# A change to a kernel

A Trainium2 kernel in raw Bass. Each change is traced through the code before it is run; then its result is given, and at the end why.

## The inputs

From the reference program:

~~~python
D_MODEL = 1024
BATCH = 1
SEQ = 1024
DEPTH = 1
DEC_BATCH = 8
DEC_SEQ = 1
PAST_LEN = 8192
PAGE_SIZE = 128
D_MIX = 2 * D_MODEL
D_SSD = D_MIX // 2
SSD_HEAD_DIM = 64
SSD_HEADS = D_SSD // SSD_HEAD_DIM
SSD_STATE = 128
SSD_GROUPS = 2
CONV_K = 4
SSD_CONV_DIM = D_SSD + 2 * SSD_GROUPS * SSD_STATE
D_MLSTM = D_MIX - D_SSD
MLSTM_HEADS = 4
MLSTM_DK = D_MLSTM // MLSTM_HEADS
MLSTM_DV = D_MLSTM // MLSTM_HEADS
CHUNK = 128
PEER_HEADS = 8
PEER_NKEYS = 128
PEER_EXPERTS = PEER_NKEYS * PEER_NKEYS
PEER_DKEY = 256
PEER_TOPK = 16
PEER_BLOCK = 256
ALPHA = (2.0 * DEPTH) ** 0.25
BETA = (8.0 * DEPTH) ** -0.25
LN_EPS = 1e-5
IN_SPLITS = (D_SSD, SSD_CONV_DIM, SSD_HEADS, D_MLSTM, D_MLSTM, D_MLSTM, MLSTM_HEADS, MLSTM_HEADS)
IN_COLS = sum(IN_SPLITS)
kernel_name = 'hybrid_ssd_mlstm_peer_step'
~~~

The reference program's inputs, by name, type and shape:

~~~text
x_prompt: float32 [1, 1024, 1024]
x_sample: float32 [8, 1, 1024]
state_ssd: float32 [1, 8, 16, 64, 128]
state_ssd_conv: float32 [1, 8, 3, 1536]
state_mlstm_c: float32 [1, 8, 4, 256, 256]
state_mlstm_n: float32 [1, 8, 4, 256]
state_mlstm_m: float32 [1, 8, 4]
state_mlstm_conv: float32 [1, 8, 3, 1024]
w_in: float32 [1, 1024, 5656]
conv_ssd_w: float32 [1, 4, 1536]
conv_ssd_b: float32 [1, 1536]
dt_bias: float32 [1, 16]
a_log: float32 [1, 16]
d_skip: float32 [1, 16]
ssd_norm_g: float32 [1, 1024]
conv_m_w: float32 [1, 4, 1024]
conv_m_b: float32 [1, 1024]
w_mq: float32 [1, 4, 256, 256]
w_mk: float32 [1, 4, 256, 256]
b_igate: float32 [1, 4]
b_fgate: float32 [1, 4]
mlstm_norm_g: float32 [1, 4, 256]
w_out: float32 [1, 2048, 1024]
ln1_g: float32 [1, 1024]
ln1_b: float32 [1, 1024]
peer_wq: float32 [1, 1024, 2048]
peer_keys: float32 [1, 8, 2, 128, 128]
peer_u: float32 [1, 16384, 1024]
peer_v: float32 [1, 16384, 1024]
ln2_g: float32 [1, 1024]
ln2_b: float32 [1, 1024]
~~~

## The kernel

This version passes the check below. Parts that the changes do not touch are left out, as marked.

~~~python
import concourse.bass as bass
from concourse import mybir
from concourse.alu_op_type import AluOpType as ALU
from contextlib import ExitStack
import numpy as np
P = 128
D = 1024
KD = D // P
SEQ = 1024
CH = 128
NCH = SEQ // CH
NSMP = 8
NTOK = SEQ + NSMP
NPAD = SEQ + CH
NH, HD, NST, NG = 16, 64, 128, 2
MH, DK = 4, 256
KT = DK // P
NCT = 20
BT0, CT0, UT0 = 8, 10, 12
PH, NK, TOPK = 8, 128, 16
NE = NK * NK
NHC = 2 * PH
# ... lines 23 to 25 left out
TN = NTOK // 3
ALPHA = 2.0 ** 0.25
# ... lines 28 to 33 stand in the diff
    def __init__(self, eng, sem, base=0, plain=None):
        self.eng, self.sem, self.base, self.plain, self.n = eng, sem, base, plain, 0
    def link(self, ins):
        ins.then_inc(self.sem, 1)
        self.n += 1
        self.eng.wait_ge(self.sem, self.base + self.n)
# ... lines 40 to 42 left out
def steps(eng, n, first=0):
# ... lines 44 to 53 left out
def free(eng, sem, value):
    if not isinstance(value, int) or value > 0:
        eng.wait_ge(sem, value)
def build(nc, a, o):
    f32, f32r = mybir.dt.float32, mybir.dt.float32r
    ACT = mybir.ActivationFunctionType
    def dram(name, shape, dt=f32):
        return nc.dram_tensor(name, shape, dt).ap()
    cht_d = dram("cht_d", (NCH, P, NCT, CH))
    chs_d = dram("chs_d", (P, NCT, NSMP))
    tok_d = dram("tok_d", (6, NTOK, 512))
    rows_d = dram("rows_d", (NCH, NROW, CH))
    rows_s_d = dram("rows_s_d", (NROW, NSMP))
    wp_d = dram("wp_d", (NHC, P, KD, NK))
    mixt_d = dram("mixt_d", (NPAD // CH, P, 16, CH))
    bc_d = dram("bc_d", (NSMP, 4, P))
    ych_d = dram("ych_d", (P, 8, NSMP))
    top = ExitStack()
    with top:
# ... lines 73 to 80 left out
        PB = top.enter_context(nc.psum_tensor("PB", [P, 8, 512], f32))
        ident = top.enter_context(nc.sbuf_tensor("ident", [P, P], f32))
        def two(b):
            return PB[:, b:b + 2, :].rearrange("p a n -> p (a n)")
        s_pre = nc.alloc_semaphore(name="scan_preloaded")
        with ExitStack() as ctx:
            def sb(name, shape, dt=f32):
                return ctx.enter_context(nc.sbuf_tensor(name, shape, dt))
            with ExitStack() as early:
                def sbe(name, shape):
                    return early.enter_context(nc.sbuf_tensor(name, shape, f32))
# ... lines 92 to 101 left out
            with ExitStack() as tok:
                def sbt(name, shape, dt=f32):
                    return tok.enter_context(nc.sbuf_tensor(name, shape, dt))
# ... lines 105 to 464 left out
                    def split(parts, src, half, done, n):
                        pool.sem_inc(s_go, 1)
                        nc.gpsimd.tensor_copy(parts[0][:, :, :], src).then_inc(half, 1)
                        pool.wait_ge(half, n)
                        nc.gpsimd.tensor_tensor(parts[1][:, :, :], src, parts[0][:, :, :].bitcast(f32), ALU.subtract).then_inc(done, 1)
# ... lines 470 to 582 left out
        end_phase()
# ... lines 584 to 598 stand in the diff
    B = NSMP
    def sb(name, shape, dt=f32):
        return ctx.enter_context(nc.sbuf_tensor(name, shape, dt))
    def sb2(name, shape):
        return [sb(f"{name}{q}", shape) for q in range(2)]
    wmq, wmk, rb, cht, rows_all = pre
    rows = rows_all[0:NROW, :]
# ... lines 606 to 612 stand in the diff
    def heads(ap, n):
        return ap.rearrange("p (h n) -> p h n", n=n)
    def wide(ap, n):
        return ap.unsqueeze(2).to_broadcast([ap.shape[0], ap.shape[1], n])
    gs, gm, dsk = sb("gs", [P, D]), sb("gm", [P, D]), sb("dsk", [P, NH])
    maskp, onec = sb("maskp", [P, CH]), sb("onec", [P, 1])
    zo = sb("zo", [P, 4, 512])
# ... lines 620 to 625 left out
    xtok, xdt, xdec, dx = (sb(n, [P, D]) for n in ("xtok", "xdt", "xdec", "dx"))
    kw = sb("kw", [P, D])
    hT, cst, nst = sb("hT", [P, D]), sb("cst", [P, MH * KT, DK + 1]), sb("nst", [P, MH * KT])
    ysb, yst, sq, og = (sb(n, [P, D]) for n in ("ysb", "yst", "sq", "og"))
    nx, num = sb("nx", [P, MH, DK + 1]), sb("num", [P, MH, DK + 1])
# ... lines 631 to 638 stand in the diff
    cs, vb = [cs0, sb("cs1", [P, MH * KT, DK])], [vb0, sb("vb1", [P, D])]
# ... lines 640 to 657 stand in the diff
    DVE_LINKS = 9
    def gate_y(ch, r, z, y):
        ch.link(V.tensor_tensor(y, y, z, ALU.mult))
        V.tensor_tensor_reduce(out=sq[0:r, :], in0=y, in1=y, scale=1.0 / D, scalar=EPS,
                               op0=ALU.mult, op1=ALU.add, accum_out=rs[0:r, 0:1])
# ... lines 663 to 667 left out
    def head_out(dve, ch, r, em, n, y, num, qn, den, og, meanwhile=None):
# ... lines 669 to 689 left out
        V.tensor_tensor(heads(mix[0:r, D:2 * D], DK), num[:, :, 0:DK], heads(og, DK), ALU.mult).then_inc(s["dve_mix"], 1)
    def root(act, r, n):
        act.wait_ge(s["dve_var"], n + 1)
        S.activation(rs[0:r, :], rs[0:r, :], ACT.Ln).then_inc(s["act_ln"], 1)
        act.wait_ge(s["act_ln"], n + 1)
        S.activation(rs[0:r, :], rs[0:r, :], ACT.Exp, scale=-0.5).then_inc(s["act_rs"], 1)
    def mix_transposes(pe, r, n):
        pe.wait_ge(s["dve_mix"], n + 1)
        for j in range(16):
            last = T.transpose(PB[:, 4 + j // 4, (j % 4) * CH:(j % 4) * CH + r], mix[0:r, j * P:(j + 1) * P], ident[0:r, 0:r])
        last.then_inc(s["pe_tr"], 1)
# ... lines 701 to 719 stand in the diff
        @block.sync
        def _(sp):
            for i, q in pairs():
# ... lines 723 to 734 left out
                else:
                    sp.dma_start(rb[:, :, :].rearrange("p r t -> p (r t)"), rows_d[i, 0:R_DT, :].rearrange("r t -> (r t)").partition_broadcast(P)).then_inc(s["rb"], 16)
# ... lines 737 to 743 stand in the diff
                    sp.dma_start(dsk[:, :], a["d_skip"].partition_broadcast(P)).then_inc(s["w"], 16)
# ... lines 745 to 747 left out
                if i == 0:
                    sp.dma_start(chs[:, :, :], chs_d[:, UT0:NCT, :]).then_inc(ss["ld"], 16)
# ... lines 750 to 757 stand in the diff
                sp.dma_start(vb[q][:, :].rearrange("p (j n) -> p j n", j=2),
                             tok_d[2:4, bass.ds(i + SEQ, 1), :].rearrange("j b n -> (j b) n").partition_broadcast(P)).then_inc(s_in[q], 16)
                free(sp, s["dve_mix"], i)
                sp.sem_inc(s["passed"], 1)
# ... lines 762 to 768 left out
            sp.wait_ge(ss["outer"], NCH - 1)
# ... lines 770 to 795 stand in the diff
                            last = T.matmul(PB[32 * h:32 * h + B, bank, 0:DK], chs[:, h * KT + k, :], w[:, h, k, :],
                                            start=k == 0, stop=k == KT - 1, tile_position=(0, 32 * h))
                last.then_inc(ss["qk"], 1)
            def sample_turn():
                pe.wait_ge(ss["qkr"], 1)
                for w in range(2):
# ... lines 802 to 813 stand in the diff
                free(pe, s["dve_c1"], i)
                pe.wait_ge(s["rows"], 16 * (i + 1))
                pe.sem_inc(s["passed"], 1)
# ... lines 817 to 838 left out
                pe.sem_inc(s["passed"], 1)
# ... lines 840 to 854 left out
                for h in range(NH):
                    last = T.matmul(two(0)[:, h * HD:(h + 1) * HD], L[:, h, :], xdt[:, h * HD:(h + 1) * HD], start=True, stop=True)
# ... lines 857 to 862 stand in the diff
                pe.wait_ge(s["dve_att"], i + 1)
                if i:
# ... lines 865 to 870 stand in the diff
                last.then_inc(s["pe_hn"], 1)
                pe.wait_ge(s["dve_y"], i + 1)
# ... lines 873 to 878 stand in the diff
# ... lines 879 to 889 left out
                pe.wait_ge(s["dve_num"], i + 1)
# ... lines 891 to 929 stand in the diff
                for h in range(MH):
                    last = S.copy(qkr[32 * h:32 * h + B, :, :], PB[32 * h:32 * h + B, 6:8, 0:DK])
                last.then_inc(ss["qkr"], 1)
                act.wait_ge(ss["qkt"], 1)
                def turned(w):
# ... lines 935 to 947 stand in the diff
# ... lines 948 to 982 left out
                else:
# ... lines 984 to 991 stand in the diff
# ... lines 992 to 997 left out
                    for k in range(KT):
# ... lines 999 to 1028 stand in the diff
            pool.wait_ge(s["mask"], 1)
# ... lines 1030 to 1032 left out
            for i, q in pairs():
# ... lines 1034 to 1042 left out
                G.tensor_tensor(heads(dx[:, :], HD), heads(xtok[:, :], HD), wide(dsk[:, :], HD), ALU.mult).then_inc(s["pool_dx"], 1)
                pool.wait_ge(s["act_small"], i + 1)
                free(pool, s["pe_hn"], i)
                G.tensor_tensor(heads(xdec[:, :], HD), heads(xdt[:, :], HD), wide(e_de[q][:, :], HD), ALU.mult).then_inc(s["pool_xdec"], 1)
                pool.wait_ge(s["zo"], 32 * (i + 1))
                free(pool, s["dve_mix"], i)
# ... lines 1049 to 1070 stand in the diff
                V.tensor_tensor(pr[:, :, :], ns[:, :, :], qs, ALU.mult).then_inc(ss["cur"], 1)
                dve.wait_ge(ss["cur"], 1)
# ... lines 1073 to 1078 stand in the diff
                dve.wait_ge(s["act_xt"], i + 1)
                free(dve, s["pe_y"], i)
                free(dve, s["pool_xdec"], i)
                V.tensor_tensor(heads(xdt[:, :], HD), heads(xtok[:, :], HD), wide(cols[q][:, R_DT:R_DT + NH], HD), ALU.mult).then_inc(s["dve_xdt"], 1)
# ... lines 1083 to 1092 left out
                V.tensor_tensor(L[:, NH:NH + MH, :], L[:, NH:NH + MH, :], heads(PB[:, 2, :], CH), ALU.mult).then_inc(s["dve_att"], 1)
                if i == 0:
# ... lines 1095 to 1103 stand in the diff
                dve.wait_ge(s["pe_hn"], i + 1)
                V.tensor_tensor(hT[:, :], hT[:, :], two(6), ALU.add).then_inc(s["dve_h"], 1)
# ... lines 1106 to 1110 left out
                dve.wait_ge(s["act_nx"], i + 1)
# ... lines 1112 to 1117 stand in the diff
                    last.then_inc(s["dve_" + done], 1)
                dve.wait_ge(s["dve_num"], i + 1)
# ... lines 1120 to 1138 stand in the diff
    ORDER = (0, 1, 5, 6, 2, 7, 3, 4, 8)
# ... lines 1140 to 1151 left out
    def dram(name, shape, dt=f32):
        return nc.dram_tensor(name, shape, dt).ap()
# ... lines 1154 to 1186 left out
    with ExitStack() as ctx:
        def sb(name, shape, dt=f32):
            return ctx.enter_context(nc.sbuf_tensor(name, shape, dt))
        with ExitStack() as first:
            first.enter_context(nc.sbuf_tensor("wo_hold", [P, 16, D], f32))
            wp = first.enter_context(nc.sbuf_tensor("wp", [P, NHC, KD, NK], f32))
        with ExitStack() as second:
            def sb2(name, shape):
                return second.enter_context(nc.sbuf_tensor(name, shape, f32))
# ... lines 1196 to 1215 left out
        wd, hg = sb("wd", [P, 2, TD]), sb("hg", [P, 2, TD])
# ... lines 1217 to 1226 stand in the diff
        pos = sb("pos", [P, PH, TOPK], u32)
        pa = sb("pa", [P, PH, TOPK], u32)
        paf = (pos[:, :, :].bitcast(f32), pa[:, :, :].bitcast(f32))
        iof = sb("iof", [P, P])
        iou = work[:, 0:P].bitcast(mybir.dt.int32)
        starts = sb("starts", [P, TOPK])
        io = iof[:, 0:TOPK]
        ones4 = sb("ones4", [P, TOPK], u32)
        res = sb("res", [P, 4, PH, TOPK])
        topv = res[:, 0, :, :]
        res_ix = res[:, 3, :, :].rearrange("p h k -> p (h k)").bitcast(u32)
        exf = sb("exf", [P, PH, TOPK])
        sg = sb("sg", [P, PH])
        st6, mv = sb("st6", [P, 2, 6]), sb("mv1", [P, 2])
        ub, vbf = sb("ub", [P, NB, D]), sb("vbf", [P, NB, D])
        gix = [sb(f"gix{n}", [P, 2, PH, TOPK]) for n in range(2)]
        gixv = [sb(f"gixv{n}", [P, HK], u32)[:, :] for n in range(2)]
        hid, wg, wgv = sb("hid", [P, 2, TOPK]), sb("wg", [P, 2, TOPK]), sb("wgv", [P, 2, TOPK])
        dg, fold = sb("dg", [P, 2, 2, 64]), sb("fold", [P, 64])
        x1g_a, acc_a = sb("x1g", [P, D]), sb("acc", [P, D])
# ... lines 1247 to 1265 left out
        s_mt = [sem(f"mixt{n}") for n in range(2)]
# ... lines 1267 to 1281 left out
        with nc.Block() as block:
# ... lines 1283 to 1290 stand in the diff
                    if p == 1:
                        sp.wait_ge(s["x1c"], 1)
                    free(sp, s["x1t"], p)
                    free(sp, s["x1st"], 16 * (p - 1))
                    sp.dma_start(x1[:, :], a["x_tok"][tok(ORDER[p]), :]).then_inc(s["xr"], 16)
                def wide(dst, name, done):
                    sp.dma_start(dst, a[name].partition_broadcast(P)).then_inc(done, 16)
# ... lines 1298 to 1351 left out
                def load_xs(n):
# ... lines 1353 to 1368 stand in the diff
                    q, at = background(t)
# ... lines 1370 to 1478 left out
                    pool.sem_inc(s["passed"], 1)
# ... lines 1480 to 1491 left out
                    pool.sem_inc(s["passed"], 1)
# ... lines 1493 to 1508 left out
                        pool.sem_inc(s["passed"], 1)
# ... lines 1510 to 1512 left out
                    pool.sem_inc(s["passed"], 1)
                    gather(vbf[:, b, :], "peer_v", ixs[:, b:b + 1], s_vs[b])
            @block.vector
            def _(dve):
                ch = Chain(dve, c_p, 0, s["passed"])
                def norm1(p, step):
                    if step == 0:
                        dve.wait_ge(s["mixg"], 4 * p + 1)
                        dve.wait_ge(s["xr"], 16 * (p + 1))
                        V.scalar_tensor_tensor(x1[:, :], x1[:, :], ALPHA, two(2), ALU.mult, ALU.add).then_inc(s["stt"], 1)
                        dve.wait_ge(s["stt"], p + 1)
                    elif step == 1:
                        V.bn_stats(st6[:, 0, :], x1[:, 0:512])
                        ch.link_plain(V.bn_stats(st6[:, 1, :], x1[:, 512:D]))
                    elif step == 2:
                        ch.link(V.bn_aggr(mv[:, :], st6[:, :, :]))
                        V.tensor_scalar(mv[:, 1:2], mv[:, 1:2], EPS, None, ALU.add).then_inc(s["var"], 1)
                    elif step == 3:
                        dve.wait_ge(s["sq"], p + 1)
                        ch.link(V.reciprocal(mv[:, 1:2], mv[:, 1:2]))
                    elif step == 4:
                        dve.wait_ge(s["gl1"], 16)
                        V.scalar_tensor_tensor(x1[:, :], x1[:, :], mv[:, 0:1], gb1[:, :], ALU.subtract, ALU.mult).then_inc(s["mulg"], 1)
                        dve.wait_ge(s["mulg"], p + 1)
                    else:
                        dve.wait_ge(s["gl2"], 16)
                        V.scalar_tensor_tensor(x1[:, :], x1[:, :], mv[:, 1:2], gb2[:, :], ALU.mult, ALU.add).then_inc(s["x1"], 1)
# ... lines 1540 to 1545 left out
                    dve.sem_inc(s["passed"], 1)
# ... lines 1547 to 1638 left out
                        V.tensor_scalar(mv7[:, 1:2], mv7[:, 1:2], EPS, None, ALU.add).then_inc(s["yvar"], 1)
# ... lines 1640 to 1652 left out
                        V.scalar_tensor_tensor(acc[r], x1g[r], ALPHA, two(0), ALU.mult, ALU.add).then_inc(s["ysum"], 1)
                    else:
                        V.tensor_tensor(acc[r], acc[r], two(0), ALU.add).then_inc(s["ysum"], 1)
# ... lines 1656 to 1673 left out
                def u_low(b, x):
# ... lines 1675 to 1680 stand in the diff
                V.memset(ones4[:, :], TOPK - 1)
                V.tensor_tensor(fold[:, :], ident[:, 0:64], ident[:, 64:128], ALU.add)
# ... lines 1683 to 1693 stand in the diff
# ... lines 1694 to 1805 left out
            def _(act):
# ... lines 1807 to 1972 left out
                act.wait_ge(s["stored"], 16 * (NCH + 2))
# ... lines 1974 to 1980 stand in the diff
                        free(pe, s["stt"], p)
                    for h in range(2):
                        last = T.matmul(PB[:, 2 + h, :], mt[:, m % 2, j % 4, :], wo[:, j, h * 512:(h + 1) * 512], start=j == 0, stop=j == 15)
                    if j % 4 == 3:
                        last.then_inc(s["mixg"], 1)
                def transposes(p):
                    pe.wait_ge(s["x1"], p + 1)
                    free(pe, s["scc"], 4 * p)
                    pe.sem_inc(s["passed"], 1)
                    for j in range(KD):
                        last = T.transpose(PB[:, 6 + j // 4, (j % 4) * CH:(j % 4 + 1) * CH], x1[:, j * P:(j + 1) * P], ident[:, :])
# ... lines 1992 to 2002 stand in the diff
# ... lines 2003 to 2008 left out
                    pe.sem_inc(s["passed"], 1)
# ... lines 2010 to 2024 left out
                def block_v(b):
# ... lines 2026 to 2030 left out
                    for d in range(ND):
                        for n in range(2):
                            last = T.matmul(PB[:, 2 * d + n, :], wd[:, b % 2, d * CH:(d + 1) * CH], vbd[b % 8][:, n * 512:(n + 1) * 512],
# ... lines 2034 to 2046 stand in the diff
                for t in range(SD):
# ... lines 2048 to 2089 left out
                        pe.sem_inc(s["passed"], 1)
# ... lines 2091 to 2107 left out
                        pe.sem_inc(s["passed"], 1)
# ... lines 2109 to 2179 left out
    outs = {"y": (NTOK, D), "conv_p": (NCT, P, 3), "conv_s": (NCT, P, 3, NSMP), "p_ssd": (P, D),
            "p_c": (P, MH * KT, DK), "p_n": (P, MH * KT), "p_m": (MH, 1), "s_ssd": (NSMP, NH * HD, NST),
            "s_c": (NSMP, MH * DK, DK), "s_n": (P, MH * KT, NSMP), "s_m": (MH, NSMP)}
# ... lines 2183 to 2188 left out
    for name, shape in outs.items():
# ... lines 2190 to 2205 left out
~~~

## The check

Each version is built for the chip and then run in the instruction-level simulator with its race detector on. The run must end, and the outputs must be finite and agree with the reference within bounds. A version can fail by a data race, a semaphore race, a deadlock, NaN or inf, wrong values, a read of memory that it has not written, or a refusal by the build. The simulator fills memory that was never written with NaN and refuses most reads of bytes that still belong to an earlier tile.

## Change 1, to the kernel above

~~~diff
--- before.py
+++ after.py
@@ -28,6 +28,8 @@
 EPS = 1e-5
 BIG = 1e30
 NEG = -3e38
+MT_AT = 156288
+MIX_GAP = (MT_AT - 98944) // 4
 R_NACS, R_M, R_WLOG, R_DT, R_G, R_MT, NROW = 0, 16, 20, 24, 40, 44, 48
 NB = 4
 class Chain:
@@ -584,15 +586,18 @@
         s_wo = [nc.alloc_semaphore(name=f"w_out{n}") for n in range(4)]
         with ExitStack() as late:
             wo = late.enter_context(nc.sbuf_tensor("wo", [P, 16, D], f32))
-            mt0 = late.enter_context(nc.sbuf_tensor("mt0", [P, 12, CH], f32))
+            wp0 = late.enter_context(nc.sbuf_tensor("wp_first", [P, 4, KD, NK], f32))
+            late.enter_context(nc.sbuf_tensor("late_gap", [P, MIX_GAP], f32))
+            first = [late.enter_context(nc.sbuf_tensor(n, shape, f32))
+                     for n, shape in (("mt", [P, 2, 4, CH]), ("x1", [P, D]), ("x1T", [P, KD, CH]), ("gb1", [P, D]), ("gb2", [P, D]))]
         with ExitStack() as ctx:
-            build_scan(nc, a, o, ctx, sem, PB, ident, two, wo, s_wo, s_pre, pre, mt0, cht_d, chs_d, ych_d, tok_d, rows_d, rows_s_d, mixt_d)
+            build_scan(nc, a, o, ctx, sem, PB, ident, two, wo, s_wo, s_pre, pre, wp0, first, wp_d, cht_d, chs_d, ych_d, tok_d, rows_d, rows_s_d, mixt_d)
         end_phase()
         build_peer(nc, a, o, locals())
 def pairs():
     for i in range(NCH):
         yield i, i % 2
-def build_scan(nc, a, o, ctx, sem, PB, ident, two, wo, s_wo, s_pre, pre, mt0, cht_d, chs_d, ych_d, tok_d, rows_d, rows_s_d, mixt_d):
+def build_scan(nc, a, o, ctx, sem, PB, ident, two, wo, s_wo, s_pre, pre, wp0, first, wp_d, cht_d, chs_d, ych_d, tok_d, rows_d, rows_s_d, mixt_d):
     f32 = mybir.dt.float32
     ACT = mybir.ActivationFunctionType
     V, S, G, T = nc.vector, nc.scalar, nc.gpsimd, nc.tensor
@@ -606,7 +611,10 @@
     sb("wmq_hold", [P, MH, KT, DK]), sb("wmk_hold", [P, MH, KT, DK])
     sb("rb_hold", [P, R_DT, CH])
     vb0, cs0 = sb("vb0", [P, D]), sb("cs0", [P, MH * KT, DK])
-    sb("rows_hold", [P, CH]), sb("states_gap", [P, 8 * NST + 3 * P])
+    sb("rows_hold", [P, CH])
+    rsb, qkr, chs = sb("rsb", [P, NROW, B]), sb("qkr", [P, 2, DK]), sb("chs", [P, NCT - UT0, B])
+    onesq, gch = sb("onesq", [P, P]), sb("gch", [P, 8])
+    sb("states_gap", [P, 8 * NST + 3 * P - NROW * B - 2 * DK - (NCT - UT0) * B - P - 8])
     sb("cht_hold", [P, NCT, CH])
     qT, kT = sb("qT", [P, MH * KT, CH]), sb("kT", [P, MH * KT, CH])
     L = sb("L", [P, NH + MH, CH])
@@ -631,8 +639,6 @@
     den = sb("den", [P, 8])
     stt, mv, rs = sb("stt", [P, MH, 6]), sb("mv", [P, MH, 2]), sb("rs", [P, 5])
     mix, mixT = sb("mix", [P, 2 * D]), sb("mixT", [P, 16, CH])
-    chs = sb("chs", [P, NCT - UT0, B])
-    rsb = sb("rsb", [P, NROW, B])
     scl = sb("scl", [P, 20, B])
     wos, ks, qs = (scl[:, lo:hi, :] for lo, hi in ((0, 4), (4, 12), (12, 20)))
     wss = sb("wss", [P, MH, B])
@@ -640,18 +646,22 @@
     t4 = sb("t4s", [P, MH * KT, DK])
     ns, pr = sb("ns", [P, 8, B]), sb("pr", [P, 8, B])
     ych = sb("ych", [P, 8, B])
-    nrow = sb("nrow", [P, DK])
-    qkr = sb("qkr", [P, 2, DK])
-    e_ems, den_s = sb("e_ems", [B, MH]), sb("den_s", [B, 8])
-    z_s, o_s, y_s, num_s = dx[0:B, :], xdt[0:B, :], xtok[0:B, :], yst[0:B, :]
-    num_d = nc.dram_tensor("num_d", (B, D), f32).ap()
+    qsm = sb("qsm", [P, B * (B * MH * KT + 1)])
+    numr, orow, grow = sb("numr", [P, DK]), sb("orow", [P, DK]), sb("grow", [P, DK])
+    emr, denr, rsr = sb("emr", [P, 1]), sb("denr", [P, 2]), sb("rsr", [P, 1])
+    sttr, mvr = sb("sttr", [P, 6]), sb("mvr", [P, 2])
+    ysq, rsy = sb("ysq", [P, 8, B]), sb("rsy", [P, B])
+    mixs = sb("mixs", [P, 16, B])
+    mt0 = sb("mt0", [P, 16, CH])
+    z_s = t4[0:B, 0:4, :]
+    mte, x1e, _, g1e, b1e = first
     s = {n: sem("scan_" + n) for n in (
         "w wqk setup mask rows ch rb v zo pe_a pe_b pe_bk act_k pe_kk pe_st pe_tr pe_y pe_ys pe_hn pe_ni pe_nx pe_c1 pe_c2 "
         "act_xt act_small act_l act_qk act_l2 act_mt act_nx pool_l pool_arg pool_xdec pool_dx pool_hs pool_og "
         "dve_xdt dve_kw dve_mm dve_att dve_y dve_ys dve_h dve_num dve_var act_ln act_rs dve_c1 dve_c2 dve_mix "
-        "outs stored passed pad mt0").split()}
+        "outs stored passed mt0 x0 mt1 wp0 mix0").split()}
     ss = {n: sem("smp_" + n) for n in (
-        "ld zo qk qkr qkt qkc exp arg nst cur outer c_new num numc num_out num_in den end").split()}
+        "ld zeroed pad z_turned y2 ysum yvar yln yrs qk qkr qkt qkc exp arg nst cur outer c_new num numc den den_kept var ln rs mix turned kept stored").split()}
     s_in = [sem(f"smp_states_loaded{q}") for q in range(2)]
     s_out = [sem(f"smp_states_stored{q}") for q in range(2)]
     c_d, c_p = sem("dve_chain_scan"), sem("dve_chain_smp")
@@ -701,19 +711,16 @@
     def mix_store(act, r, n):
         act.wait_ge(s["pe_tr"], n + 1)
         free(act, s["stored"], 16 * n)
-        if r < CH:
-            act.wait_ge(s["pad"], 1)
         for j in range(4):
             last = S.copy(mixT[:, 4 * j:4 * j + 4, 0:r], PB[:, 4 + j, :].rearrange("p (a n) -> p a n", n=CH)[:, :, 0:r])
         last.then_inc(s["act_mt"], 1)
         act.wait_ge(s["act_mt"], n + 1)
         act.dma_start(mixt_d[n], mixT[:, :, :]).then_inc(s["stored"], 16)
-    def sample_stores(eng, n):
-        eng.wait_ge(ss["numc"], n + 1)
-        for h in range(MH):
-            eng.dma_start(num_d[n:n + 1, h * DK:(h + 1) * DK], nrow[32 * h + n:32 * h + n + 1, :]).then_inc(ss["num_out"], 16)
+    def sample_store(eng, n):
         eng.wait_ge(ss["c_new"], n + 1)
         eng.dma_start(o["s_c"][bass.ds(n, 1)].rearrange("b (j p) v -> p (b j) v", p=P), cs[n % 2][:, :, :]).then_inc(s_out[n % 2], 16)
+    def quarter(ap, h):
+        return ap[32 * h:32 * h + B]
     def by_head(ap):
         return ap.rearrange("p (h k) b -> p h k b", k=KT)
     with nc.Block() as block:
@@ -737,7 +744,14 @@
                     free(sp, s["pe_ys"], i)
                     sp.dma_start(cht[:, :, :], cht_d[i]).then_inc(s["ch"], 16)
                 if i >= 2:
-                    sample_stores(sp, i - 2)
+                    sample_store(sp, i - 2)
+                if i == 2:
+                    for h in range(MH):
+                        sp.dma_start(quarter(orow, h), tok_d[4 + h // 2, SEQ:NTOK, h % 2 * DK:h % 2 * DK + DK]).then_inc(ss["ld"], 16)
+                        sp.dma_start(quarter(grow, h), a["mlstm_g"][h * DK:(h + 1) * DK].partition_broadcast(B)).then_inc(ss["ld"], 16)
+                if i == 3:
+                    sp.wait_ge(s["stored"], 16)
+                    sp.dma_start(mt0[:, :, :], mixt_d[0]).then_inc(s["mt0"], 16)
                 if i == 0:
                     sp.dma_start(gs[:, :], a["ssd_g"].partition_broadcast(P)).then_inc(s["w"], 16)
                     sp.dma_start(gm[:, :], a["mlstm_g"].partition_broadcast(P)).then_inc(s["w"], 16)
@@ -750,8 +764,12 @@
                     sp.dma_start(rsb[:, :, :], rows_s_d.partition_broadcast(P)).then_inc(ss["ld"], 16)
                     sp.dma_start(ns[:, :, :], a["n_state"]).then_inc(ss["ld"], 16)
                     sp.dma_start(ych[:, :, :], ych_d).then_inc(ss["ld"], 16)
-                    sp.dma_start(e_ems[:, :], rows_s_d[R_MT:R_MT + MH, :].rearrange("h b -> b h"),
-                                  allow_slow_non_contiguous=True).then_inc(ss["ld"], 16)
+                    sp.dma_start(z_s.rearrange("b (j x) n -> b j (x n)", j=2), tok_d[0:2, SEQ:NTOK, :].rearrange("j t n -> t j n")).then_inc(ss["ld"], 16)
+                    sp.dma_start(gch[:, :], a["ssd_g"].rearrange("(j p) -> p j", p=P), allow_slow_non_contiguous=True).then_inc(ss["ld"], 16)
+                    sp.wait_ge(ss["zeroed"], 1)
+                    sp.dma_start(mixt_d[NCH].rearrange("p j t -> p (j t)"), cst[:, :, :].rearrange("p j n -> p (j n)")[:, 0:16 * CH]).then_inc(ss["pad"], 16)
+                    for h in range(MH):
+                        sp.dma_start(quarter(emr, h), rows_s_d[R_MT + h, :].unsqueeze(1), allow_slow_non_contiguous=True).then_inc(ss["ld"], 16)
                 free(sp, s_out[q], 16 * (i // 2))
                 free(sp, ss["outer"], i - 1)
                 sp.dma_start(cs[q][:, :, :], a["c_state"][bass.ds(i, 1)].rearrange("b (j p) v -> p (b j) v", p=P)).then_inc(s_in[q], 16)
@@ -770,26 +788,31 @@
             late_w_out(1)
             sp.wait_ge(s["pe_b"], NCH)
             late_w_out(0)
+            sample_store(sp, NCH - 2)
             sp.wait_ge(s["dve_y"], NCH)
-            sp.wait_ge(s["pe_y"], NCH)
-            sp.wait_ge(s["pool_xdec"], NCH)
-            for dst, j in ((z_s, 0), (o_s, 4)):
-                sp.dma_start(dst.rearrange("p (j n) -> p j n", j=2),
-                             tok_d[j:j + 2, SEQ:NTOK, :].rearrange("j t n -> t j n")).then_inc(ss["zo"], 16)
             sp.wait_ge(s["pe_ys"], NCH)
             sp.wait_ge(s_out[0], 16 * NCH // 2)
             late_w_out(2)
             sp.wait_ge(s["pe_nx"], NCH)
             late_w_out(3)
-            sp.wait_ge(s["pe_ni"], NCH)
-            sp.wait_ge(s["stored"], 16)
-            sp.dma_start(mt0[:, :, :], mixt_d[0, :, 0:12, :]).then_inc(s["mt0"], 16)
-            sp.wait_ge(s["mt0"], 16)
-            sp.wait_ge(s_wo[3], 16)
+            sp.wait_ge(s["dve_mix"], NCH)
+            sp.dma_start(x1e[:, :], a["x_tok"][0:CH, :]).then_inc(s["x0"], 16)
+            sp.dma_start(g1e[:, :], a["ln1_g"].partition_broadcast(P)).then_inc(s["x0"], 16)
+            sp.dma_start(mte[:, 0, :, :], mixt_d[1, :, 0:4, :]).then_inc(s["mt1"], 16)
+            for j in range(4):
+                sp.dma_start(wp0[:, j, :, :], wp_d[j]).then_inc(s["wp0"], 16)
+            sp.wait_ge(s["pe_tr"], NCH)
+            sp.dma_start(b1e[:, :], a["ln1_b"].partition_broadcast(P)).then_inc(s["x0"], 16)
+            sp.wait_ge(s["x0"], 48)
+            sp.wait_ge(s["mt1"], 16)
+            sp.wait_ge(s["wp0"], 64)
         @block.tensor
         def _(pe):
             def sample_start():
-                pe.wait_ge(ss["ld"], 16 * 5)
+                pe.wait_ge(ss["ld"], 16 * 10)
+                for j in range(8):
+                    last = T.transpose(PB[:, 4, j * B:(j + 1) * B], z_s.rearrange("b j n -> b (j n)")[:, j * P:(j + 1) * P], ident[0:B, 0:B])
+                last.then_inc(ss["z_turned"], 1)
                 for k in range(KT):
                     for w, bank in ((wmq, 6), (wmk, 7)):
                         for h in range(MH):
@@ -802,12 +825,13 @@
                     for e in range(KT):
                         last = T.transpose(PB[:, 2, (w * KT + e) * P:(w * KT + e + 1) * P], qkr[:, w, e * P:(e + 1) * P], ident[:, :])
                 last.then_inc(ss["qkt"], 1)
-            def sample_num(n):
+            def sample_num(n, bank=2):
                 pe.wait_ge(ss["c_new"], n + 1)
                 for e in range(2):
                     for k in range(KT):
                         for h in range(MH):
-                            last = T.matmul(PB[32 * h:32 * h + B, 2, e * P:(e + 1) * P], qs[:, h * KT + k, :],
+                            j = (n * MH * KT + h * KT + k) * B
+                            last = T.matmul(PB[32 * h:32 * h + B, bank, e * P:(e + 1) * P], qsm[:, j:j + B],
                                             cs[n % 2][:, h * KT + k, e * P:(e + 1) * P], start=k == 0, stop=k == KT - 1, tile_position=(0, 32 * h))
                 last.then_inc(ss["num"], 1)
             for i, q in pairs():
@@ -857,6 +881,8 @@
                 last.then_inc(s["pe_y"], 1)
                 free(pe, s["act_mt"], i)
                 free(pe, s["dve_h"], i)
+                if i == 0:
+                    pe.wait_ge(ss["y2"], 1)
                 for g in range(NG):
                     last = T.matmul(PB[:, 4 + g, :], cht[:, CT0 + g, :], hT[:, g * 512:(g + 1) * 512], start=True, stop=True)
                 last.then_inc(s["pe_ys"], 1)
@@ -865,6 +891,7 @@
                     sample_num(i - 1)
                 else:
                     sample_turn()
+                    T.matmul(PB[:, 3, 320:384], onesq[:, :], ysq[:, :, :].rearrange("p a b -> p (a b)"), start=True, stop=True).then_inc(ss["ysum"], 1)
                 pe.wait_ge(s["pool_xdec"], i + 1)
                 for g in range(NG):
                     last = T.matmul(PB[:, 6 + g, :], btok[:, g * NST:(g + 1) * NST], xdec[:, g * 512:(g + 1) * 512], start=True, stop=True)
@@ -873,6 +900,7 @@
                 free(pe, ss["numc"], i)
                 if i == 0:
                     pe.wait_ge(ss["qkc"], 1)
+                    pe.wait_ge(ss["yvar"], 1)
                 for h in range(MH):
                     for k in range(KT):
                         last = T.matmul(PB[:, h, 0:DK + 1], qT[:, h * KT + k, :], cst[:, h * KT + k, :], start=k == 0, stop=k == KT - 1)
@@ -891,39 +919,36 @@
                 for j in range(4, 8):
                     last = T.matmul(PB[:, j, 0:DK + 1], kw[:, j * P:(j + 1) * P], v1[:, j // KT, :], start=True, stop=True)
                 last.then_inc(s["pe_c2"], 1)
+            def first_mix(lo, hi):
+                for j in range(lo, hi):
+                    if j % 4 == 0:
+                        pe.wait_ge(s_wo[j // 4], 16)
+                    for h in range(2):
+                        last = T.matmul(PB[:, 2 + h, :], mt0[:, j, :], wo[:, j, h * 512:(h + 1) * 512], start=j == 0, stop=j == 15)
+                return last
             pe.wait_ge(s["dve_c1"], NCH)
-            sample_num(NCH - 1)
-            pe.wait_ge(s["dve_c2"], NCH)
+            pe.wait_ge(s["mt0"], 16)
             for h in range(MH):
                 for k in range(KT):
-                    T.matmul(PB[0:B, 0, h:h + 1], pr[:, h * KT + k, :], onec[:, :], start=k == 0, stop=k == KT - 1)
-            for j in range(8):
-                last = T.transpose(two(4)[0:B, j * P:(j + 1) * P], ych[:, j, :], ident[:, :])
+                    last = T.matmul(PB[32 * h:32 * h + B, 1, 0:1], pr[:, h * KT + k, :], onec[:, :], start=k == 0, stop=k == KT - 1, tile_position=(0, 32 * h))
             last.then_inc(ss["den"], 1)
-            def first_mix(j):
-                if j % 4 == 0:
-                    pe.wait_ge(s_wo[j // 4], 16)
-                for h in range(2):
-                    T.matmul(PB[:, 2 + h, :], mt0[:, j, :], wo[:, j, h * 512:(h + 1) * 512], start=j == 0, stop=False)
-            pe.wait_ge(s["mt0"], 16)
-            pe.wait_ge(ss["numc"], NCH)
-            for j in range(3):
-                first_mix(j)
-            pe.wait_ge(ss["end"], 1)
+            first_mix(0, 4)
+            sample_num(NCH - 1, 0)
+            first_mix(4, 6)
             mix_transposes(pe, P, NCH - 1)
-            for j in range(3, 9):
-                first_mix(j)
-            pe.wait_ge(s["act_mt"], NCH)
-            mix_transposes(pe, B, NCH)
-            for j in range(9, 12):
-                first_mix(j)
+            pe.wait_ge(ss["mix"], 1)
+            for e in range(KT):
+                last = T.transpose(PB[:, 1, (e + 1) * P:(e + 2) * P], numr[:, e * P:(e + 1) * P], ident[:, :])
+            last.then_inc(ss["turned"], 1)
+            first_mix(6, 16).then_inc(s["mix0"], 1)
+            pe.wait_ge(s["mix0"], 1)
         @block.scalar
         def _(act):
             S.preload_act_table_set("natural_log_exp_and_others")
             def sample_start():
-                act.wait_ge(ss["ld"], 16 * 5)
+                act.wait_ge(ss["ld"], 16 * 10)
                 S.activation(wos, rsb[:, R_WLOG:R_WLOG + MH, :], ACT.Exp)
-                S.activation(e_ems[:, :], e_ems[:, :], ACT.Exp, scale=-1.0)
+                S.activation(emr[:, :], emr[:, :], ACT.Exp, scale=-1.0)
                 act.wait_ge(ss["arg"], 1)
                 S.activation(wss[:, :, :], wss[:, :, :], ACT.Exp).then_inc(ss["exp"], 1)
                 act.wait_ge(ss["qk"], 1)
@@ -935,13 +960,6 @@
                     return PB[:, 2, w * DK:(w + 1) * DK].rearrange("p (k h x) -> p h k x", k=KT, h=MH)[:, :, :, 0:B]
                 S.copy(by_head(qs), turned(0))
                 S.activation(by_head(ks), turned(1), ACT.Copy, scale=DK ** -0.5).then_inc(ss["qkc"], 1)
-            def sample_out(n):
-                act.wait_ge(ss["num"], n + 1)
-                free(act, ss["num_out"], 64 * n)
-                S.copy(nrow[:, :], PB[:, 2, 0:DK]).then_inc(ss["numc"], 1)
-                act.wait_ge(ss["numc"], n + 1)
-                if n >= NCH - 2:
-                    sample_stores(act, n)
             act.wait_ge(s["setup"], 1)
             for i, q in pairs():
                 act.wait_ge(s["pe_a"], i + 1)
@@ -984,8 +1002,11 @@
                     mix_store(act, P, i - 1)
                 act.wait_ge(ss["cur"], 1)
                 act.wait_ge(s_in[q], 32 * ((i - q) // 2 + 1))
-                if i:
-                    sample_out(i - 1)
+                if i == 1:
+                    act.wait_ge(ss["yvar"], 1)
+                    S.activation(rsy[:, :], rsy[:, :], ACT.Ln).then_inc(ss["yln"], 1)
+                    act.wait_ge(ss["yln"], 1)
+                    S.activation(rsy[:, :], rsy[:, :], ACT.Exp, scale=-0.5).then_inc(ss["yrs"], 1)
                 free(act, ss["c_new"], i)
                 for h in range(MH):
                     if h == 2:
@@ -999,30 +1020,33 @@
                         j = h * KT + k
                         last = S.activation(t4[:, j, :], vb[q][:, h * DK:(h + 1) * DK], ACT.Copy, scale=ks[:, j, i:i + 1])
                 last.then_inc(ss["outer"], 1)
+            act.wait_ge(ss["den"], 1)
+            S.copy(denr[:, 0:1], PB[:, 1, 0:1]).then_inc(ss["den_kept"], 1)
             root(act, P, NCH - 1)
-            sample_out(NCH - 1)
-            act.wait_ge(ss["den"], 1)
-            act.wait_ge(s["dve_num"], NCH)
-            act.wait_ge(s["pool_dx"], NCH)
-            act.wait_ge(s["dve_xdt"], NCH)
-            act.wait_ge(ss["num_out"], 64 * NCH)
-            act.dma_start(num_s, num_d[:, :]).then_inc(ss["num_in"], 16)
-            S.copy(den_s[:, 0:4], PB[0:B, 0, 0:4])
-            S.copy(y_s, two(4)[0:B, :]).then_inc(ss["end"], 1)
+            act.dma_start(o["p_ssd"], hT[:, :]).then_inc(s["outs"], 16)
+            act.dma_start(o["s_n"], ns[:, :, :]).then_inc(s["outs"], 16)
             act.wait_ge(s["dve_c2"], NCH)
             S.copy(nst[:, :].unsqueeze(2), cst[:, :, DK:DK + 1]).then_inc(ss["nst"], 1)
-            act.dma_start(o["p_ssd"], hT[:, :]).then_inc(s["outs"], 16)
             act.dma_start(o["p_c"], cst[:, :, 0:DK]).then_inc(s["outs"], 16)
             act.wait_ge(ss["nst"], 1)
             act.dma_start(o["p_n"], nst[:, :]).then_inc(s["outs"], 16)
-            act.dma_start(o["s_n"], ns[:, :, :]).then_inc(s["outs"], 16)
+            sample_store(act, NCH - 1)
+            act.wait_ge(ss["var"], 1)
+            S.activation(rsr[:, :], rsr[:, :], ACT.Ln).then_inc(ss["ln"], 1)
+            act.wait_ge(ss["ln"], 1)
+            S.activation(rsr[:, :], rsr[:, :], ACT.Exp, scale=-0.5).then_inc(ss["rs"], 1)
             mix_store(act, P, NCH - 1)
-            root(act, B, NCH)
-            mix_store(act, B, NCH)
+            act.wait_ge(ss["turned"], 1)
+            S.copy(mixs[:, 8:16, :].rearrange("p (h k) b -> p h k b", k=KT),
+                   PB[:, 1, P:3 * P].rearrange("p (k h x) -> p h k x", k=KT, h=MH)[:, :, :, 0:B]).then_inc(ss["kept"], 1)
+            act.wait_ge(ss["kept"], 1)
+            act.wait_ge(ss["pad"], 16)
+            act.dma_start(mixt_d[NCH, :, :, 0:B], mixs[:, :, :], allow_slow_non_contiguous=True).then_inc(ss["stored"], 16)
             act.wait_ge(s["outs"], 64)
             for q in range(2):
                 act.wait_ge(s_out[q], 16 * B // 2)
-            act.wait_ge(s["stored"], 16 * (NCH + 1))
+            act.wait_ge(s["stored"], 16 * NCH)
+            act.wait_ge(ss["stored"], 16)
         @block.gpsimd
         def _(pool):
             G.memset(maskp[:, :], 0.0).then_inc(s["mask"], 1)
@@ -1049,22 +1073,28 @@
                 G.tensor_tensor(og[:, :], zo[:, 2:4, :].rearrange("p a n -> p (a n)"), gm[:, :], ALU.mult).then_inc(s["pool_og"], 1)
                 pool.wait_ge(s["pe_ys"], i + 1)
                 G.tensor_tensor(heads(hT[:, :], HD), heads(hT[:, :], HD), wide(e_hd[q][:, :], HD), ALU.mult).then_inc(s["pool_hs"], 1)
-            pool.wait_ge(ss["zo"], 32)
-            G.tensor_tensor(o_s, o_s, gm[0:B, :], ALU.mult).then_inc(s["pool_og"], 1)
         @block.vector
         def _(dve):
             V.memset(onec[:, :], 1.0)
             V.memset(hT[:, :], 0.0)
             V.memset(cst[:, :, :], 0.0)
             V.memset(qkr[:, :, :], 0.0)
+            V.memset(onesq[:, :], 1.0)
+            for tile in (qsm, numr, orow, grow):
+                V.memset(tile[:, :], 0.0)
+            V.memset(emr[:, :], 0.0).then_inc(ss["zeroed"], 1)
             V.memset(v1[:, :, DK:DK + 1], 1.0).then_inc(s["setup"], 1)
             dve.wait_ge(s["setup"], 1)
             cp = Chain(dve, c_p, 0, s["passed"])
             def sample_start():
-                dve.wait_ge(ss["ld"], 16 * 5)
+                dve.wait_ge(ss["ld"], 16 * 10)
                 V.tensor_tensor(wss[:, :, :], rsb[:, R_G:R_G + MH, :], rsb[:, R_M:R_M + MH, :], ALU.subtract).then_inc(ss["arg"], 1)
+                dve.wait_ge(ss["z_turned"], 1)
+                cp.link(V.tensor_tensor(ych[:, :, :], ych[:, :, :], PB[:, 4, 0:64].rearrange("p (a b) -> p a b", b=B), ALU.mult))
+                V.tensor_tensor(ysq[:, :, :], ych[:, :, :], ych[:, :, :], ALU.mult).then_inc(ss["y2"], 1)
                 dve.wait_ge(ss["exp"], 1)
                 dve.wait_ge(ss["qkc"], 1)
+                V.tensor_copy(qsm[:, :].rearrange("p (n x) -> p n x", n=B)[:, :, 0:MH * KT * B:B], qs.rearrange("p j b -> p b j"))
                 cp.link(V.tensor_tensor(by_head(ks), by_head(ks), wss[:, :, :].unsqueeze(2).to_broadcast([P, MH, KT, B]), ALU.mult))
                 cp.link(V.tensor_tensor(by_head(ns[:, :, :]), by_head(ns[:, :, :]), wos.unsqueeze(2).to_broadcast([P, MH, KT, B]), ALU.mult))
                 cp.link(V.tensor_tensor(ns[:, :, :], ns[:, :, :], ks, ALU.add))
@@ -1073,6 +1103,11 @@
             def sample_end(n):
                 dve.wait_ge(ss["outer"], n + 1)
                 V.tensor_tensor(cs[n % 2][:, :, :], cs[n % 2][:, :, :], t4[:, :, :], ALU.add).then_inc(ss["c_new"], 1)
+            def sample_sum(n, bank=2):
+                dve.wait_ge(ss["num"], n + 1)
+                if n:
+                    dve.wait_ge(ss["numc"], n)
+                V.tensor_tensor(numr[:, :], numr[:, :], PB[:, bank, 0:DK], ALU.add).then_inc(ss["numc"], 1)
             z = zo[:, 0:2, :].rearrange("p a n -> p (a n)")
             for i, q in pairs():
                 ch = Chain(dve, c_d, DVE_LINKS * i, s["passed"])
@@ -1095,9 +1130,21 @@
                     sample_start()
                 if i:
                     sample_end(i - 1)
+                if i == 3:
+                    dve.wait_ge(ss["yrs"], 1)
+                    dve.wait_ge(ss["ld"], 16 * 18)
+                    cp.link(V.tensor_tensor(ych[:, :, :], ych[:, :, :], rsy[:, :].unsqueeze(1).to_broadcast([P, 8, B]), ALU.mult))
+                    V.tensor_tensor(mixs[:, 0:8, :], ych[:, :, :], wide(gch[:, :], B), ALU.mult)
+                    cp.link(V.tensor_tensor(orow[:, :], orow[:, :], grow[:, :], ALU.mult))
                 dve.wait_ge(s["pe_y"], i + 1)
                 dve.wait_ge(s["pool_dx"], i + 1)
                 V.tensor_tensor(ysb[:, :], two(0), dx[:, :], ALU.add).then_inc(s["dve_y"], 1)
+                if i:
+                    sample_sum(i - 1)
+                else:
+                    dve.wait_ge(ss["ysum"], 1)
+                    cp.link(V.tensor_reduce(rsy[:, :], PB[:, 3, 320:384].rearrange("p (a b) -> p b a", b=B), mybir.AxisListType.X, ALU.add))
+                    V.tensor_scalar(rsy[:, :], rsy[:, :], 1.0 / D, EPS, ALU.mult, ALU.add).then_inc(ss["yvar"], 1)
                 dve.wait_ge(s["pe_ys"], i + 1)
                 V.tensor_tensor(heads(yst[:, :], HD), heads(two(4), HD), wide(e_ea[q][:, :], HD), ALU.mult).then_inc(s["dve_ys"], 1)
                 dve.wait_ge(s["pool_hs"], i + 1)
@@ -1112,6 +1159,8 @@
                 V.tensor_tensor(num[:, :, :], PB[:, 4:8, 0:DK + 1], nx[:, :, :], ALU.add).then_inc(s["dve_num"], 1)
                 for half, done in ((0, "c1"), (1, "c2")):
                     dve.wait_ge(s["pe_" + done], i + 1)
+                    if i == 0 and half == 0:
+                        dve.wait_ge(ss["pad"], 16)
                     for h in (2 * half, 2 * half + 1):
                         last = V.scalar_tensor_tensor(cst[:, 2 * h:2 * h + 2, :], cst[:, 2 * h:2 * h + 2, :], e_wo[q][:, h:h + 1],
                                                       PB[:, 2 * h:2 * h + 2, 0:DK + 1], ALU.mult, ALU.add)
@@ -1120,19 +1169,27 @@
                 head_out(dve, ch, P, e_em[q][:, :], i, ysb[:, :], num[:, :, :], num[:, :, DK], den[:, :], og[:, :],
                          (lambda: sample_end(NCH - 1)) if i == NCH - 1 else None)
                 assert ch.n == DVE_LINKS, ch.n
-            dve.wait_ge(s["dve_mix"], NCH)
-            dve.wait_ge(ss["end"], 1)
-            dve.wait_ge(ss["zo"], 32)
-            gate_y(cp, B, z_s, y_s)
-            dve.wait_ge(ss["num_in"], 16)
-            head_out(dve, cp, B, e_ems[:, :], NCH, y_s, heads(num_s, DK), den_s[:, 0:4], den_s[:, :], o_s)
-            dve.wait_ge(s["stored"], 16 * NCH)
-            V.memset(mixT[:, :, :], 0.0).then_inc(s["pad"], 1)
+            dve.wait_ge(ss["den_kept"], 1)
+            cp.link(V.scalar_tensor_tensor(denr[:, 1:2], denr[:, 0:1], -1.0, denr[:, 0:1], ALU.mult, ALU.max))
+            cp.link(V.tensor_tensor(denr[:, 1:2], denr[:, 1:2], emr[:, :], ALU.max))
+            cp.link(V.reciprocal(denr[:, 1:2], denr[:, 1:2]))
+            V.tensor_tensor(denr[:, 0:1], denr[:, 1:2], denr[:, 1:2], ALU.mult)
+            sample_sum(NCH - 1, 0)
+            dve.wait_ge(ss["numc"], NCH)
+            cp.link(V.bn_stats(sttr[:, :], numr[:, :]))
+            cp.link(V.bn_aggr(mvr[:, :], sttr[:, :]))
+            cp.link(V.tensor_tensor(rsr[:, :], mvr[:, 1:2], denr[:, 0:1], ALU.mult))
+            V.tensor_scalar(rsr[:, :], rsr[:, :], EPS, None, ALU.add).then_inc(ss["var"], 1)
+            dve.wait_ge(ss["rs"], 1)
+            cp.link(V.tensor_tensor(rsr[:, :], rsr[:, :], denr[:, 1:2], ALU.mult))
+            cp.link(V.tensor_scalar(numr[:, :], numr[:, :], mvr[:, 0:1], rsr[:, :], ALU.subtract, ALU.mult))
+            V.tensor_tensor(numr[:, :], numr[:, :], orow[:, :], ALU.mult).then_inc(ss["mix"], 1)
 def build_peer(nc, a, o, L_):
     f32, f32r, u32 = mybir.dt.float32, mybir.dt.float32r, mybir.dt.uint32
     ACT = mybir.ActivationFunctionType
     X = mybir.AxisListType.X
-    PB, ident, two, sem, wo, s_wo = (L_[k] for k in ("PB", "ident", "two", "sem", "wo", "s_wo"))
+    PB, ident, two, sem, wo, wp0 = (L_[k] for k in ("PB", "ident", "two", "sem", "wo", "wp0"))
+    mt, x1, x1T, gb1, gb2 = L_["first"]
     mixt_d, wp_d = (L_[k] for k in ("mixt_d", "wp_d"))
     V, S, T = nc.vector, nc.scalar, nc.tensor
     GATHERED, DENSE, SAMPLE = 5, (5, 6, 7), 8
@@ -1217,10 +1274,7 @@
         wgs = sb("wgs", [P, NSMP, NSMP])
         sb("spare", [P, 4 * TD - NSMP * NSMP])
         work = sb("work", [P, 2 * D])
-        mt = sb("mt", [P, 2, 4, CH])
-        x1 = sb("x1", [P, D])
-        x1T = sb("x1T", [P, KD, CH])
-        gb1, gb2 = sb("gb1", [P, D]), sb("gb2", [P, D])
+        sb("first_hold", [P, 2 * 4 * CH + 4 * D])
         vals = sb("vals", [P, NHC, TOPK])
         idx = sb("idx", [P, NHC, TOPK], u32)
         idf = idx[:, :, :].bitcast(f32)
@@ -1283,8 +1337,8 @@
             @block.sync
             def _(sp):
                 def load_mt(p, g):
-                    m = 4 * p + g - 3
-                    free(sp, s["mixg"], m - 1)
+                    m = 4 * (p - 1) + g
+                    free(sp, s["mixg"], m)
                     sp.dma_start(mt[:, m % 2, :, :],
                                  mixt_d[ORDER[p], :, 4 * g:4 * g + 4, :]).then_inc(s_mt[m % 2], 16)
                 def load_x(p):
@@ -1353,16 +1407,19 @@
                     sp.dma_start(x1s[n % len(x1s)], x1_d[SEQ + n, :].partition_broadcast(P)).then_inc(s_xs[n % len(x1s)], 16)
                 def load_wp(j):
                     sp.dma_start(wp[:, j, :, :], wp_d[j]).then_inc(s_wp[j // 4], 16)
-                load_mt(0, 3)
-                load_x(0)
-                wide(gb1[:, :], "ln1_g", s["gl1"])
-                wide(gb2[:, :], "ln1_b", s["gl2"])
-                load_mt(1, 0)
-                for j in range(NHC):
+                sp.sem_inc(s["xr"], 16)
+                sp.sem_inc(s["gl1"], 16)
+                sp.sem_inc(s["gl2"], 16)
+                sp.sem_inc(s_mt[0], 16)
+                for j in range(4, 8):
                     load_wp(j)
                 load_mt(1, 1)
+                for j in range(8, 12):
+                    load_wp(j)
+                load_mt(1, 2)
+                for j in range(12, 16):
+                    load_wp(j)
                 load_x(1)
-                load_mt(1, 2)
                 load_mt(1, 3)
                 load_mt(2, 0)
                 for t in range(SD):
@@ -1675,6 +1732,11 @@
                     dve.wait_ge(s["utc"], 2 * b + x + 1)
                     V.tensor_tensor(uts[:, b % 2, 1, 4 * x:4 * x + 4, :].rearrange("p k e -> p (k e)"), PB[:, 7, :],
                                     uts[:, b % 2, 0, 4 * x:4 * x + 4, :].rearrange("p k e -> p (k e)").bitcast(f32), ALU.subtract).then_inc(s["utl"], 1)
+                for step in range(6):
+                    norm1(0, step)
+                dve.wait_ge(s["x1"], 1)
+                V.tensor_copy(x1g_a[:, :], x1[:, :]).then_inc(s["x1c"], 1)
+                dve.wait_ge(s["x1c"], 1)
                 dve.wait_ge(s["iou"], 1)
                 V.tensor_copy(iof[:, :], iou).then_inc(s["iota"], 1)
                 dve.wait_ge(s["iota"], 1)
@@ -1683,11 +1745,6 @@
                 for n, first_of in enumerate((0, 16, 32, 40, 48, 52, 56, 60, 64, 66, 68, 70, 72, 74, 76, 78)):
                     last = V.memset(starts[:, n:n + 1], float(first_of))
                 ch.link(last)
-                for step in range(6):
-                    norm1(0, step)
-                dve.wait_ge(s["x1"], 1)
-                V.tensor_copy(x1g_a[:, :], x1[:, :]).then_inc(s["x1c"], 1)
-                dve.wait_ge(s["x1c"], 1)
                 for step in range(8):
                     pick(0, 0, step)
                 for t in range(SLOTS):
@@ -1974,7 +2031,7 @@
             @block.tensor
             def _(pe):
                 def mix(p, j):
-                    m = 4 * p + j // 4 - 3
+                    m = 4 * (p - 1) + j // 4
                     if j % 4 == 0:
                         pe.wait_ge(s_mt[m % 2], 16 * (m // 2 + 1))
                     if j == 0:
@@ -1992,11 +2049,11 @@
                     last.then_inc(s["x1t"], 1)
                 def score(p, i):
                     n, kk = i // KD, i % KD
-                    if p == 0 and kk == 0:
+                    if p == 0 and kk == 0 and n:
                         pe.wait_ge(s_wp[n], 16 * 4)
                     if i == 0:
                         pe.wait_ge(s["x1tc"], p + 1)
-                    last = T.matmul(PB[:, 4 + n, :].rearrange("p (h n) -> p h n", h=4), x1T[:, kk, :], wp[:, 4 * n:4 * n + 4, kk, :],
+                    last = T.matmul(PB[:, 4 + n, :].rearrange("p (h n) -> p h n", h=4), x1T[:, kk, :], wp[:, 4 * n:4 * n + 4, kk, :] if n else wp0[:, :, kk, :],
                                     start=kk == 0, stop=kk == KD - 1)
                     if kk == KD - 1:
                         last.then_inc(s["sco"], 1)
@@ -2034,13 +2091,13 @@
                                             start=b == 0, stop=b == NBLK - 1)
                         if d == ND - 1 or b == NBLK - 1:
                             last.then_inc(s["g2"], 1)
-                pe.wait_ge(s_wo[3], 16)
-                for j in range(12, 16):
-                    mix(0, j)
+                pe.sem_inc(s["mixg"], 1)
+                for j in range(3):
+                    mix(1, j)
                 transposes(0)
                 for i in range(16):
                     score(0, i)
-                for j in range(16):
+                for j in range(3, 16):
                     mix(1, j)
                 for i in range(16, 32):
                     score(0, i)
~~~

### Trace

1. The hunks in order.
 - Constants: `MT_AT`, `MIX_GAP`.
 - Late stack: `wp_first`, a gap, and `mt`, `x1`, `x1T`, `gb1`, `gb2` replace `mt0`.
 - Scan tiles: `rsb`, `qkr`, `chs`, `onesq`, `gch` take part of `states_gap`. `qsm`, `numr`, `mixs`, `mt0` and others are new.
 - `mix_store` loses its pad wait. `sample_stores` becomes `sample_store`, which waits only for `c_new`.
 - SP: loads counted by `ld`, a pad store, mt0 at i=3, and a new tail.
 - PE: z transposes in bank 4, masked numerators, a `ysum` matmul in bank 3, and a new tail.
 - ACT: `sample_out` goes; `rsy`, `rsr` and `mixs` come.
 - DVE: memsets, `sample_sum`, row-wise norms.
 - Peer: tile 0 starts from preloaded data, `load_mt` is renumbered, and score n=0 uses `wp0`.

2. Gap size. 8·128+3·128 = 1408; less 384, 512, 64, 128 and 8 leaves 312 words, which is positive, so `cht_hold` keeps its place. The total SBUF sum cannot be formed, because lines 620 to 625 are left out.

3. Does `ld` count properly? At i=0: chs, rsb, ns, ych, z_s, gch and four emr loads make 10, so 160. At i=2 eight more make 18. Could the i=2 loads satisfy a wait for 160 early? They follow `sample_store(sp, 0)`, which waits `c_new` ≥ 1. That needs `outer`, `cur`, `qkc`, `qkt`, `qkr` and `qk`, so PE, ACT and DVE have all passed 160. This closes.

4. New zero fills. `emr`, `orow`, `grow` and `cst` are memset before `zeroed`, and SP waits for `zeroed` before the pad store and the emr loads. The pad store reads 2048 of the 2056 columns of `cst`. The first writer of `cst` after it waits `ss["pad"]` ≥ 16 at i=0, half 0. Closed.

5. Is the masked query right? `qsm` holds 8·65 = 520 words. The copy writes position n·65+8j = n·64+8j+n. PE reads `j = (n*MH*KT + h*KT + k)*B`, which is n·64+8j, for 8 columns; only column n is nonzero. For n=7, j=7 the read ends at 512. Sample n therefore adds only to row n, and the shared sum in `numr` is correct. Rows 8 to 31 of each quarter take finite leftovers, and the zeroed `emr` becomes 1 after Exp, so their reciprocals stay finite.

6. Can step 0 deadlock? PE waits `y2` before bank 4 is rewritten. DVE issues `y2` before its wait on `qkc`. PE then does `sample_turn`, ACT gives `qkc`, `ysum` follows, and DVE gives `yvar` after `dve_y`. No cycle appears. The bank 4 transposes are read by DVE before `y2`, so PE cannot overwrite them early.

7. What did the removed waits order? The old `sample_stores` began with `eng.wait_ge(ss["numc"], n + 1)`. `numc` came after ACT waited for `num`, which PE increments on the last matmul of `sample_num(n)`. So the completion of a state store implied that PE had finished reading `cs[n % 2]`. The new code has only `eng.wait_ge(ss["c_new"], n + 1)`; `c_new` is DVE's update of the state, before PE reads it.

8. Who overwrites `cs[q]`? At SP trip i the load waits `s_out[q]` ≥ 16·(i//2) and `outer` ≥ i-1. Take i=2: the store of sample 0 is complete and `outer` ≥ 1. `sample_num(0)` reads `cs[0]` in PE trip 1, after `pe_ys` reaches 2. SP's printed waits at i=2 are `pe_ys` ≥ 2, `c_new` ≥ 1, `stored` ≥ 16 only at i=3, and earlier `dve_mix` ≥ 1. `pe_ys` ≥ 2 precedes `sample_num(0)` on PE. `outer` ≥ 1 is ACT's product of sample 0, also before it. None is a completion of those matmuls. Parts of the SP trip (lines 723 to 734) are left out, so a hidden wait could cover this load; the tail is needed as a second test.

9. The tail. Relative to the scan start, wmq and wmk take 16384 bytes (wo quarter 0), and rb 12288 plus vb0 4096 is quarter 1. `cs0` therefore starts exactly at quarter 2 and fills 8192 bytes of it. The base follows from 98944-65536-16384 = 17024.

10. Before `late_w_out(2)` SP now waits `dve_y` ≥ 8, `pe_ys` ≥ 8 and `s_out[0]` ≥ 64. Sample 6 is the last in `cs0`, and PE reads it in trip 7: `pe_ys`, then the `dve_att` wait, then `sample_num(6)`. DVE in trip 7 does `sample_end(6)`, then `dve_y`, and only then `sample_sum(6)`. So `dve_y` implies `c_new` ≥ 7 but not `num` ≥ 7. The fourth store on `s_out[0]` is `sample_store(sp, NCH - 2)`, released by `c_new` ≥ 7. It reads `cs0` alongside PE and says nothing of PE's read.

11. Is there another edge? `pe_nx` ≥ 8 would follow `sample_num(6)` in PE order, but it is waited after `late_w_out(2)`. The old wait on `s_out[0]` carried the edge through `numc` ≥ 7, in `sample_out(6)` on ACT. The body of `late_w_out` is left out; its printed callers place the buffer waits outside it. The Trainium skill's DMA page gives the completion semaphore as the ordering tool; here it proves only the DMA's own read. The write of wo over `cs0` is unordered with the matmul reads.

12. Remaining places. mt, x1 and gb1 are loaded after `dve_mix` ≥ 8, and gb2, which may meet `mix`, after `pe_tr` ≥ 8. wp0 over L and gs also follows `dve_mix`. In the PE tail, banks 0 to 3 follow `dve_c1`, and bank 1 is rewritten after `mix`, which follows `den_kept`. In the peer phase, m=0 uses slot 0 with the 16 from `sem_inc`; m=2 waits `mixg` ≥ 2, reached by mix(1,3), which needs only wp heads 0 to 7. No cycle is found.

13. Weighing. Arithmetic and counts hold. The fault to expect is the lost edge from PE's state reads to the next writer of the same bytes, in the loop and, more surely, at wo quarter 2. The long state store usually lets PE finish first, so values would stay right, but an ordering check should report it. The forecast is a data race on `cs0`; the doubt is hidden SP waits.

Verdict before the run: it fails with a data race (chance of passing: 24 in 100).

### Result

The version failed with a data race.

~~~text
RaceCondition: Single-core race (core 0)
WRITE(wo) without proper synchronization with prior op READ(cs0) which is PE instruction #3868, but this WRITE is only synchronized with PE instructions through #3867. The current op is SDMA packets on HWDGE queue of SP (qSPDynamicHW) engines 0,1,2,3,4,5,6,7,8,9,10,11,12,13,14,15 (#247 on engine 0).
Prior Instruction I-4592 :  PE Matmult wait:S[smp_c_new]>=7 out=[dt.float32@PB_set+1024:[[4096, 8], [1, 128]]] in=[dt.float32@cs0_set:[[2048, 128], [1, 128]], dt.float32@qsm_set+384:[[520, 128], [1, 8]]] start_tensor_calc=True stop_tensor_calc=False tile_size=(128, 32) tile_position=(0, 0) 
Current Instruction I-3375 :  SP DMACopy wait:S[smp_states_stored0]>=64 out=[dt.float32@wo_set+8192:[[16384, 128], [1, 4096]]] in=[dt.float32@in_w_out_set+8192:[[16384, 128], [1, 4096]]] queue=qSPDynamicHW mode=Copy oob_is_err=True cce_op=AluOpType.bypass single_packet=False ant_dge_precooked=True  update:S[w_out2]+=16
~~~

## Trying a fix

Steps 7, 10 and 11 found it: `late_w_out(2)` writes over `cs0` after `smp_states_stored0` ≥ 64, while PE #3868, released by `smp_c_new` ≥ 7, still belongs to `sample_num(6)`. Step 8's loop reloads rest on the same store; waiting for `num` inside `sample_store` covers both.

~~~diff
--- before.py
+++ after.py
@@ -718,4 +718,5 @@
         act.dma_start(mixt_d[n], mixT[:, :, :]).then_inc(s["stored"], 16)
     def sample_store(eng, n):
+        eng.wait_ge(ss["num"], n + 1)
         eng.wait_ge(ss["c_new"], n + 1)
         eng.dma_start(o["s_c"][bass.ds(n, 1)].rearrange("b (j p) v -> p (b j) v", p=P), cs[n % 2][:, :, :]).then_inc(s_out[n % 2], 16)
~~~

`num` rises on the last matmul of `sample_num(n)`, so a finished store again proves PE's reads of that buffer, both for the reloads at trip n + 2 and for quarter 2. PE reaches sample 6 in trip 7, before anything in SP's tail is needed, and ACT's store of sample 7 waits on work PE does without ACT's later steps, so no cycle appears. The remaining doubt is a later fault in the new tail or peer start, which the first stop hid. Chance of passing: 71 in 100.

The patched version failed with a data race.

~~~text
RaceCondition: Single-core race (core 0)
WRITE(work) without proper synchronization with prior op READ(work) which is DVE instruction #689, but this WRITE is only synchronized with DVE instructions through #687.
Prior Instruction I-13573 : DVE TensorCopy wait:S[pk_iou]>=1 out=[dt.float32@iof_set:[[128, 128], [1, 128]]] in=[dt.int32@work_set:[[2048, 128], [1, 128]]]  update:S[pk_iota]++1
Current Instruction I-21228 : ACT TensorCopy wait:S[pk_sco]>=1 out=[dt.float32@work_set:[[2048, 128], [1, 512]]] in=[dt.float32@PB_set+2048:[[4096, 128], [1, 512]]]  update:S[pk_scc]++1
~~~

### A second try, on top of the first

The first fault is gone, with no message on `cs0`; one that it hid now shows in the peer phase. DVE #689, `V.tensor_copy(iof[:, :], iou)`, reads `work`, of which `iou` is a view, while ACT writes `work` after `pk_sco` ≥ 1, knowing DVE only through #687. The change moved `norm1(0, step)` and the copy into `x1g_a` ahead of the `iof` copy. Step 5 of `norm1` raises `x1`, PE's `transposes(0)` waits for it, and `score(0, i)` raises `sco`. Formerly the `iof` copy preceded `x1`, so that chain covered its read; now it comes later and nothing does. ACT's copy is left out, so a repair must put `iota` behind `sco` on PE. Waiting before the scores keeps the early norm.

~~~diff
--- before.py
+++ after.py
@@ -2097,4 +2097,5 @@
                     mix(1, j)
                 transposes(0)
+                pe.wait_ge(s["iota"], 1)
                 for i in range(16):
                     score(0, i)
~~~

DVE raises `iota` when the `iof` copy completes, PE passes it before the first score, and ACT's write waits for `sco` from that score, so the read is ordered before the write. DVE reaches the copy after `x1`, `x1c` and `iou`, and the printed lines before it need no score, so no deadlock is seen. The setup memsets also moved behind the norm, but their printed tiles are written apart from `work`. A further hidden fault remains possible. Chance of passing: 77 in 100.

The patched version passed the check.

The run confirms both waits together; a chip was not tried. Each cures its fault. The first orders more than needed: all eight state stores now wait for PE's reads, giving up that overlap, though the failing run passed the loop reloads unreported. The second holds tile 0's scores until `iota`. Try 2's "must put `iota` behind `sco`" is false: `sco` goes behind `iota`, and moving the `iof` copy back ahead of `norm1`, where it stood before the change, should also do; that was not run.

## Why change 1 failed

An overwrite must be ordered after every reader: a finished store proves its own read, but not that of a compute reader on another engine for which the store did not wait. Before the change ACT's `num` wait, passed on by `numc`, protected the state bytes. `num` serves because the Trainium skill's TensorE page says matmuls complete in program order.

The second rule is that a read moved behind a signal loses the cover that the signal gave.

A chip has the same missing edge at `cs0`, so a late PE read could meet w_out data; not run.

The trace in hindsight. The first cause is right; steps 7, 9, 10 and 11 decided it. Step 12, "wp0 over L and gs", is incomplete: `L` and `gs` cover 10240 + 4096 of its 16384 bytes, and the other 2048 are the first half of `gm`. Step 13 places the fault "in the loop and, more surely, at wo quarter 2". The failing run reached the tail with no report on a loop reload, so that reload is likely ordered by left-out lines, a doubt that step 8 left open. Step 11 rested on the unprinted body of `late_w_out`; the message shows that no `num` wait was hidden in it.

The trace missed the second fault. Step 12 looked at the peer phase for counts and cycles and did not ask what the early `norm1(0, step)` takes away from the `iof` copy's read of `work`.

To carry over. When a store loses a wait that came through a second reader, check each later overwrite that used the store's completion as proof that every reader was done. Do this also for a tile of another name at the same bytes. When a block that raises a signal moves ahead of a read or a write, check which conflicting access elsewhere relied on that signal to come after it.
